# An eleven-stage network of attention, convolution, recurrence and feed-forward layers

A Trainium2 kernel in Tile, and a series of changes to it. Each change is traced through the code, then its result is given.

The kernel keeps 256 tokens of a 1024-wide activation in `self.h` and runs the stages of `PLAN` over it one after another. `Stream` loads weight pieces by DMA and splits each into an F32R high part on ScalarE and a low part on VectorE or GpSimd, and TensorE forms each product with these weights from three matmuls on such parts. PSUM is used as eight one-bank tiles under the tags `A` and `B`, four slots each, so that one side takes new products while the other accumulates a down projection. In `mixer1` the generator `choose` picks 64 keys per query with repeated `dv.max` and `dv.match_replace`, one round per `yield`. No semaphore is written by hand: Tile orders every read and write of a tile as the code traces them, and it frees a slot when the accesses of its tile are finished.

## The inputs

The reference program's inputs, by name, type and shape:

~~~text
x: float32 [1, 256, 1024]
n1_g: float32 [1, 1024]
ffn1_w_in: float32 [1, 1024, 5632]
ffn1_w_out: float32 [1, 2816, 1024]
n2_g: float32 [1, 1024]
w_in: float32 [1, 1024, 4936]
rel_bias: float32 [1, 8, 257]
w_branch_a: float32 [1, 512, 1024]
w_branch_b: float32 [1, 512, 1024]
w_out: float32 [1, 1024, 1024]
n3_g: float32 [1, 1024]
ffn2_w_in: float32 [1, 1024, 5632]
ffn2_w_out: float32 [1, 2816, 1024]
nf_g: float32 [1024]
norm_gains_2: float32 [4, 4, 1024]
sb_w_qkv_2: float32 [2, 1024, 3072]
sb_w_o_2: float32 [2, 1024, 1024]
conv_w_in_2: float32 [1, 1024, 3072]
conv_w_2: float32 [1, 3, 1024]
conv_w_out_2: float32 [1, 1024, 1024]
gla_w_in_2: float32 [1, 1024, 3088]
gla_w_gate_up_2: float32 [1, 16, 512]
gla_b_gate_2: float32 [1, 512]
gla_head_norm_2: float32 [1, 4, 256]
gla_w_o_2: float32 [1, 1024, 1024]
ffn_w_up_2: float32 [4, 1024, 4096]
ffn_w_down_2: float32 [4, 4096, 1024]
~~~

## The kernel

This version passes the check below. Parts that the changes do not touch are left out, as marked.

~~~python
import math
from contextlib import ExitStack
import numpy as np
import concourse.bass as bass
import concourse.tile as tile
from concourse import mybir
from concourse._compat import with_exitstack
F32 = mybir.dt.float32
F32R = mybir.dt.float32r
I32 = mybir.dt.int32
AF = mybir.ActivationFunctionType
OP = mybir.AluOpType
PSUM = bass.MemoryType.PSUM
P = 128
T = 256
KB = 8
D = 1024
FF1 = 2816
EPS = 1e-6
BIG = 1e30
LAT = 0.0
NO_KEY, TAKEN = -3e38, -3.4e38
GLA_SCALE = 128 ** -0.5
V_N1, V_N2, V_N3, V_NF, V_NG, V_CW, V_HN, V_BG = 0, 8, 16, 24, 32, 160, 184, 192
class Stream:
    RAW = 4
    HL = 5
    AHEAD = 3
    def __init__(self, nc, raw, hl, pieces):
        self.nc, self.rawp, self.hlp = nc, raw, hl
        self.pieces = pieces
        self.raw, self.hi, self.lo = {}, {}, {}
        self.loaded = 0
        self.clk, self.ready = 0.0, 0.0
        self.at = {}
        self.mark = 1 << 30
        self.todo = []
        self.half = 0
        self.cur = -1
    def load(self):
        i, h = divmod(self.loaded, 2)
        if i >= len(self.pieces):
            return
        src, (a, b) = self.pieces[i]
        t = self.rawp.tile([P, 1024], F32, name=f"raw{i}_{h}", tag="raw", bufs=self.RAW)
        self.nc.sync.dma_start(t[:, :a // 2 * b].rearrange("p (a b) -> p a b", a=a // 2),
                               src[:, h * a // 2:(h + 1) * a // 2, :])
        self.raw[self.loaded] = t
        self.ready = self.at[self.loaded] = max(self.ready, self.clk + LAT) + 1.5
        self.loaded += 1
    def step(self, eng=None):
# ... lines 52 to 58 left out
        if h == 0:
            self.hi[i] = self.hlp.tile([P, 2048], F32R, name=f"hi{i}", tag="hi", bufs=self.HL)
            self.lo[i] = self.hlp.tile([P, 2048], F32R, name=f"lo{i}", tag="lo", bufs=self.HL)
# ... lines 62 to 66 left out
    def flush(self):
        for lo, raw, hi, eng in self.todo:
            eng.tensor_sub(lo, raw, hi.bitcast(F32))
            self.load()
        self.todo = []
    def first(self, src, x, done):
        nc = self.nc
        raw = {}
        for q in range(4):
            nc.sync.dma_start(x[:, 2 * q:2 * q + 2, :], src[:, 2 * q:2 * q + 2, :])
            for i in range(2):
                w, (a, b) = self.pieces[i]
                if q % 2 == 0:
                    raw[i, q // 2] = self.rawp.tile([P, 1024], F32, name=f"raw{i}_{q // 2}", tag="raw", bufs=self.RAW)
                t = raw[i, q // 2].rearrange("p (a b) -> p a b", b=256)
                nc.sync.dma_start(t[:, 2 * (q % 2):2 * (q % 2) + 2, :b], w[:, 2 * q:2 * q + 2, :])
        self.hi = {i: self.hlp.tile([P, 2048], F32R, name=f"hi{i}", tag="hi", bufs=self.HL) for i in range(2)}
        self.lo = {i: self.hlp.tile([P, 2048], F32R, name=f"lo{i}", tag="lo", bufs=self.HL) for i in range(2)}
        self.loaded = self.half = 4
        self.clk += 7
        for q in range(4):
            for k in (2 * q, 2 * q + 1):
                done(k)
            for i in range(2):
                w, (a, b) = self.pieces[i]
                step = 1 if q == 0 and i == 0 else 2
                ops = []
                for k in range(2 * q, 2 * q + 2, step):
                    r = raw[i, q // 2].rearrange("p (a b) -> p a b", b=256)[:, k % 4:k % 4 + step, :b]
                    hi, lo = (t[i][:, k * b:(k + step) * b].rearrange("p (a b) -> p a b", b=b)
                              for t in (self.hi, self.lo))
                    nc.scalar.copy(hi, r)
                    ops.append((lo, r, hi))
                for lo, r, hi in ops:
                    nc.vector.tensor_sub(lo, r, hi.bitcast(F32))
                if q % 2 == 1:
                    self.load()
    def tick(self, eng=None, n=2):
        self.flush()
        full = 2 * (self.cur + 1 + self.AHEAD)
        for _ in range(n if self.half < full - 2 else 1):
            if self.half < min(full, self.mark) and self.at.get(self.half, 1e9) <= self.clk:
                self.step(eng)
# ... lines 110 to 120 left out
def up_piece(w, c0, n=256):
    return (w[:, c0:c0 + n].rearrange("(k p) c -> p k c", p=P), (KB, n))
def down_piece(w, r0, n=256):
    return (w[r0:r0 + n, :].rearrange("(k p) c -> p k c", p=P), (n // P, D))
class Net:
    def __init__(self, ctx, tc, aps):
        self.tc, self.nc, self.aps = tc, tc.nc, aps
        ep = ctx.enter_context
        self.cp = ep(tc.tile_pool(name="cp", bufs=1))
        self.rawp = ep(tc.tile_pool(name="rawp", bufs=1))
        self.hlp = ep(tc.tile_pool(name="hlp", bufs=1))
        self.xp = ep(tc.tile_pool(name="xp", bufs=1))
        self.tp = ep(tc.tile_pool(name="tp", bufs=1))
        self.ps = ep(tc.tile_pool(name="ps", bufs=1, space=PSUM))
# ... lines 135 to 139 left out
    def nm(self, s):
        self.uid += 1
        return f"{s}_{self.uid}"
    def tmp(self, tag, n=T, dt=F32, bufs=2):
        return self.tp.tile([P, n], dt, name=self.nm(tag), tag=tag, bufs=bufs)
    def stmp(self, tag, n=T, dt=F32, bufs=2):
        return self.sp.tile([P, n], dt, name=self.nm(tag), tag=tag, bufs=bufs)
    def bank(self, other=False):
        tag = "AB"[self.side ^ other]
        return self.ps.tile([P, 512], F32, name=self.nm("bank"), tag=tag, bufs=4)
    def acc_banks(self, other=True):
        return [self.bank(other).rearrange("p (m t) -> p m t", t=T) for _ in range(4)]
    def v2(self, t):
        return t.rearrange("p (m t) -> p m t", t=T)
    def bc(self, s, n=2):
        return s[:, None, :T].to_broadcast([P, n, T])
    def xpair(self, dt=F32R):
        return [self.xp.tile([P, KB, T], dt, name=self.nm(n), tag=n, bufs=2) for n in ("xhi", "xlo")]
    def mm3(self, out, w, wk, x, xk, first, last, skip=False):
        mm = self.nc.tensor.matmul
        mm(out, w[0][wk], x[0][xk], start=first, stop=False, skip_group_check=skip)
        mm(out, w[0][wk], x[1][xk], start=False, stop=False, skip_group_check=skip)
        mm(out, w[1][wk], x[0][xk], start=False, stop=last, skip_group_check=skip)
    def split(self, src, hi, lo, g=None):
        nc = self.nc
        if g is None:
            nc.scalar.copy(hi, src)
            nc.vector.tensor_sub(lo, src, hi.bitcast(F32))
        else:
            nc.scalar.activation(hi, src, AF.Copy, scale=g)
            nc.vector.scalar_tensor_tensor(lo, src, g, hi.bitcast(F32), op0=OP.mult, op1=OP.subtract)
    def up(self, x, evac=None, nblk=2, mid=None):
        w = self.st.use()
        b = self.bank().rearrange("p (m t) -> p m t", t=T)
        for m in range(nblk):
            self.st.tick(n=1 if self.bg else 2)
            for k in range(KB):
                self.mm3(b[:, m, :], w, (slice(None), k, slice(m * P, m * P + P)), x,
                         (slice(None), k), k == 0, k == KB - 1)
            self.st.clk += 2.6
            if mid is not None and m == 0:
                mid()
            self.step(m)
            if m == 0 or evac is None:
                self.st.flush()
        if evac is not None:
            evac(b)
            self.st.flush()
        return b
    def up_kouter(self, x, n=2, blks=(2, 2), hold=False):
        ws = [self.st.use() for _ in range(n)]
        if hold:
            self.st.mark = self.st.loaded
        bs = [self.bank().rearrange("p (m t) -> p m t", t=T) for _ in range(n)]
        mm = self.nc.tensor.matmul
        for k in range(KB):
            for xi, wis in ((0, (0, 1)), (1, (0,))):
                for j in range(n):
                    c = min(P, ws[j][0].shape[2])
                    for m in range(blks[j]):
                        for wi in wis:
                            mm(bs[j][:c, m, :], ws[j][wi][:, k, m * c:m * c + c], x[xi][:, k, :],
                               start=k == 0 and xi == 0 and m == 0 and wi == 0,
                               stop=k == KB - 1 and xi == 1, skip_group_check=True)
            self.st.clk += 0.32 * sum(blks[:n])
            if k % 2 == 1:
                self.st.tick()
        return bs
    def step(self, i):
        if self.bg is not None:
            for _ in range(self.bgn[i]):
                next(self.bg, None)
    def up_tok(self, x, n=T, mid=None):
        w = self.st.use()
        b = self.bank().rearrange("p (j c) -> p j c", j=2)
        for j in range(2):
            js = slice(j * P, j * P + P)
            self.st.tick(n=1 if self.bg else 2)
            for k in range(KB):
                for i, (xi, wi) in enumerate(((0, 0), (0, 1), (1, 0))):
                    self.nc.tensor.matmul(b[:, j, :n], x[xi][:, k, js], w[wi][:, k, :n],
                                          start=k == 0 and i == 0, stop=k == KB - 1 and i == 2)
            self.st.clk += 2.6
            if mid is not None and j == 0:
# ... lines 224 to 227 left out
    def down(self, w, x, acc, first):
        for k in range(2):
            self.st.tick()
            for m in range(KB):
                self.mm3(acc[m // 2][:, m % 2, :], w, (slice(None), k, slice(m * P, m * P + P)), x,
                         (slice(None), k), first and k == 0 and m % 2 == 0, False, skip=True)
            self.st.clk += 2.6
            self.st.flush()
    def down_last(self, wxs, acc, done, first=False, lead=2, mid=None):
        n = len(wxs)
        def part(j, m):
            w, x = wxs[j]
            for k in range(2):
                self.mm3(acc[m // 2][:, m % 2, :], w, (slice(None), k, slice(m * P, m * P + P)), x,
                         (slice(None), k), first and j == 0 and k == 0 and m % 2 == 0,
                         j == n - 1 and k == 1, skip=True)
# ... lines 244 to 246 left out
        for b in range(4):
            for m in (2 * b, 2 * b + 1):
                while ahead < min(KB, m + lead):
                    if mid and ahead == mid[0]:
                        mid[1]()
# ... lines 252 to 259 left out
            else:
                self.st.flush()
    def sumsq(self, m):
        nc = self.nc
        src = self.h[:, m, :]
        if m == 0:
            self.ss = self.tmp("ss", bufs=1)
        sq = self.tmp("sq", bufs=3) if m else self.ss
        if self.early:
            nc.scalar.activation(sq, src, AF.Square)
        else:
            nc.gpsimd.tensor_mul(sq, src, src)
        if m:
            nc.gpsimd.tensor_add(self.ss, self.ss, sq)
    def rstd(self, cols=False):
        nc = self.nc
        self.st.mark = 1 << 30
        b = self.bank(True)
        nc.tensor.matmul(b[:, :T], self.ones, self.ss, start=True, stop=True)
        n = T
        if cols:
            for j in range(2):
                nc.tensor.matmul(b[:, T + j:T + j + 1], self.ss[:, j * P:j * P + P],
                                 self.ones[:, :1], start=True, stop=True)
            n = T + 2
        l = self.tmp("ln", n=T + 2, bufs=1)
        nc.scalar.activation(l[:, :n], b[:, :n], AF.Ln, scale=1.0 / D, bias=self.eps)
        s = self.tmp("rstd", n=T + 2, bufs=1)
        nc.scalar.activation(s[:, :n], l[:, :n], AF.Exp, scale=-0.5)
        return s
    def tables(self, name):
        if self.table != name:
            self.table = name
            self.nc.scalar.preload_act_table_set(name)
    def end_plain(self, wxs, acc, gnext, update, lead=2):
        xn = self.xpair()
        def done(b, ps):
            ms = (2 * b, 2 * b + 1)
            update(self.h[:, 2 * b:2 * b + 2, :], ps)
            for m in ms:
                self.split(self.h[:, m, :], xn[0][:, m, :], xn[1][:, m, :], gnext(m))
            for m in ms:
                self.sumsq(m)
        self.down_last(wxs, acc, done, lead=lead)
        return xn
    def squares(self, sq, b, src, extra=None, first=None):
        nc = self.nc
        if b >= 2:
            s = sq.pop()
            nc.vector.tensor_add(s, s, sq[0])
            sq[0] = s
        if b == 3:
            nc.vector.tensor_add(s[:, :T], s[:, :T], s[:, T:])
            if extra is not None:
                nc.vector.tensor_add(s[:, :T], s[:, :T], extra)
            sq[0] = s[:, :T]
        if first is not None:
            first()
        if b < 3:
            sq.append(self.tmp("sqw", 2 * T))
            nc.scalar.activation(self.v2(sq[-1]), src, AF.Square)
        else:
            for j in range(2):
                sq.append(self.tmp("sq", bufs=3))
                nc.scalar.activation(sq[-1], src[:, j, :], AF.Square)
    def rms_of(self, sq, eps):
        nc = self.nc
        b = self.bank()
        for i, t in enumerate(sq):
            nc.tensor.matmul(b[:, :T], self.ones, t, start=i == 0, stop=i == 2)
        self.st.clk += 4
        r = self.tmp("rpost", bufs=1)
        nc.scalar.activation(r, b[:, :T], AF.Ln, scale=1.0 / D, bias=eps)
        nc.scalar.activation(r, r, AF.Exp, scale=-0.5)
        return r
    def renew(self, xn, gnext, f, out=None):
        nc = self.nc
        def lo(m):
            nc.vector.scalar_tensor_tensor(xn[1][:, m, :], self.h[:, m, :], gnext(m), xn[0][:, m, :].bitcast(F32),
                                           op0=OP.mult, op1=OP.subtract)
            self.sumsq(m)
        for m in range(KB):
            h = self.h[:, m, :]
            f(m)
            if gnext and m < 1:
                nc.vector.tensor_scalar(xn[0][:, m, :], h, gnext(m), None, op0=OP.mult)
            elif gnext:
                nc.scalar.activation(xn[0][:, m, :], h, AF.Copy, scale=gnext(m))
            if out is not None:
                nc.sync.dma_start(out[:, m, :], h)
            if gnext and m >= 1:
                lo(m - 1)
        if gnext:
            lo(KB - 1)
    def end_norm(self, wxs, acc, gpost, gnext, extra=None, lead=2, out=None, mid=None):
        nc = self.nc
        xn = self.xpair() if gnext else None
        sq = []
# ... lines 358 to 360 left out
        def f(m):
            t = self.tmp("t")
            h = self.h[:, m, :]
            nc.vector.scalar_tensor_tensor(t, acc[m // 2][:, m % 2, :], gpost(m), r, op0=OP.mult, op1=OP.mult)
            nc.vector.tensor_add(h, h, t)
# ... lines 366 to 372 left out
        def done(b, ps):
            h = self.h[:, 2 * b:2 * b + 2, :]
            self.squares(sq, b, h, first=lambda: update(h, ps))
        self.down_last(wxs, acc, done)
        r = self.rms_of(sq, self.eps)
        def f(m):
            h = self.h[:, m, :]
            nc.vector.scalar_tensor_tensor(h, h, gnorm(m), r, op0=OP.mult, op1=OP.mult)
        self.renew(xn, gnext, f)
        return xn
    def swiglu(self, x, gnext, gnorm=None):
        nc, st = self.nc, self.st
        NCH = FF1 // T
        sg, p = {}, {}
        def gate(ps):
            g = self.stmp("wide", 2 * T, bufs=3)
            nc.vector.tensor_mul(self.v2(g), ps, self.bc(self.s))
            sg[0] = self.stmp("sg", 2 * T)
            nc.scalar.activation(sg[0], g, AF.Silu)
            nc.gpsimd.tensor_mul(self.v2(sg[0]), self.v2(sg[0]), self.bc(self.s))
        def upp(c):
            p[c] = self.hidden()
            def f(ps):
                u = self.stmp("wide", 2 * T, bufs=3)
                nc.vector.tensor_mul(self.v2(u), ps, self.v2(sg[0]))
                self.split(self.v2(u), *p[c])
            return f
        bs = self.up_kouter(x)
        bs.append(self.up(x))
        self.tables("natural_log_exp_and_others")
        self.s = self.rstd()
        self.tables("silu_and_others")
        gate(bs[0])
        upp(0)(bs[1])
        gate(bs[2])
        acc = self.acc_banks()
        for c in range(1, NCH):
            if c > 1:
                self.up(x, gate)
            self.up(x, upp(c))
            if c >= 2:
                self.down(st.use(), p[c - 2], acc, c == 2)
        def update(h, ps):
            nc.vector.scalar_tensor_tensor(h, ps, 0.5, h, op0=OP.mult, op1=OP.add)
        wx = [(st.use(), p[NCH - 2]), (st.use(), p[NCH - 1])]
        if gnorm is None:
            return self.end_plain(wx, acc, gnext, update)
        return self.end_final(wx, acc, update, gnorm, gnext)
    def hidden(self):
        return [self.sp.tile([P, 2, T], F32R, name=self.nm("p"), tag="p" + s, bufs=4) for s in ("hi", "lo")]
    def relu2(self, x, gpost, gnext, out=None):
        nc, st = self.nc, self.st
        NCH = 16
        p = {}
        def evac(c):
            p[c] = self.hidden()
            def f(ps):
                r = self.stmp("wide", 2 * T, bufs=3)
                nc.scalar.activation(self.v2(r), ps, AF.Relu)
                q = self.stmp("sg", 2 * T)
                nc.vector.tensor_mul(q, r, r)
                self.split(self.v2(q), *p[c])
            return f
# ... lines 436 to 439 left out
        for c in range(2, NCH):
            self.up(x, evac(c))
            self.down(st.use(), p[c - 2], acc, c == 2)
            if c == 3:
                b = self.bank()
                nc.tensor.matmul(b[:, :T], self.ones, self.ss, start=True, stop=True)
                v = self.stmp("v2")
                nc.vector.tensor_scalar(v, b[:, :T], 1.0 / D, EPS, op0=OP.mult, op1=OP.add)
# ... lines 448 to 451 left out
    def conv(self, x, gpost, gnext):
# ... lines 453 to 455 left out
        def c_ev(j, ps):
            cu[j] = self.stmp("wide", 2 * T, bufs=3)
            nc.vector.tensor_mul(self.v2(cu[j]), ps, self.bc(self.s2))
        def u_ev(j, ps):
            hp[j] = self.sp.tile([P, 2, T + 2], F32, name=self.nm("hp"), tag="hp", bufs=2)
# ... lines 461 to 471 left out
        def b_ev(j, ps):
            t = self.stmp("wide", 2 * T, bufs=3)
            nc.vector.tensor_mul(self.v2(t), ps, self.v2(hp[j]))
            js = slice(2 * j, 2 * j + 2)
            self.split(self.v2(t), y[0][:, js, :], y[1][:, js, :])
        bs = self.up_kouter(x, hold=True)
        self.tables("natural_log_exp_and_others")
        def mid():
            self.s = self.rstd()
            self.s2 = self.stmp("s2")
            nc.vector.tensor_mul(self.s2, self.s[:, :T], self.s[:, :T])
            c_ev(0, bs[0])
            u_ev(0, bs[1])
# ... lines 485 to 496 left out
    def vec(self, base):
        return lambda m: self.vecs[:, base + m:base + m + 1]
    def stick(self, x, gpost, gnext):
        nc, st = self.nc, self.st
        mm = nc.tensor.matmul
        G = 3 * 2 * T
        tri = self.sp.tile([P, P], F32, name=self.nm("tri"), tag="tri")
        ntri = self.sp.tile([P, P], F32R, name=self.nm("ntri"), tag="ntri")
        none = self.sp.tile([P, P], F32R, name=self.nm("none"), tag="none")
        cap = self.sp.tile([P, T], F32, name=self.nm("cap"), tag="cap")
# ... lines 507 to 509 left out
        nc.vector.tensor_copy(ntri, tri)
        nc.vector.tensor_scalar(none, self.ones, -1.0, None, op0=OP.mult)
        nc.gpsimd.memset(cap, BIG)
        nc.gpsimd.affine_select(cap, cap, pattern=[[1, T]], base=0, channel_multiplier=-1,
# ... lines 514 to 518 left out
        def qk(j, b, d, c):
            d[j] = self.sp.tile([P, 2, T], F32, name=self.nm("qk"), tag="q" if d is q else "k", bufs=2)
            nc.vector.scalar_tensor_tensor(d[j], b, c, self.bc(self.s), op0=OP.mult, op1=OP.mult)
        def val(j, b):
            v[j] = self.sp.tile([P, 2, T], F32, name=self.nm("v"), tag="v", bufs=2)
            for i in range(2):
                nc.scalar.activation(v[j][:, i, :], b[:, i, :], AF.Copy, scale=self.s[:, T + i:T + i + 1])
        def scores(j, bank):
            z[j] = zs = [bank() for _ in range(4)]
            for i in range(2):
                for e in range(2):
# ... lines 530 to 537 left out
            hi = self.sp.tile([P, G], F32R, name=self.nm("sphi"), tag="sphi")
            lo = self.sp.tile([P, G], F32R, name=self.nm("splo"), tag="splo")
            zm = self.sp.tile([P, G], F32, name=self.nm("zm"), tag="zm")
            a = self.sp.tile([P, G], F32, name=self.nm("za"), tag="za")
            sp[j] = hi, lo
            for i in range(4):
# ... lines 544 to 552 left out
                nc.scalar.activation(a[:, c], a[:, c], AF.Exp, scale=-1.0)
                nc.scalar.activation(a[:, c], a[:, c], AF.Ln, bias=self.ones[:, :1])
            for i in range(3):
                c = slice(i * 2 * T, (i + 1) * 2 * T)
                nc.vector.scalar_tensor_tensor(a[:, c], zm[:, c], 0.0, a[:, c], op0=OP.max, op1=OP.add)
                self.split(a[:, c], hi[:, c], lo[:, c])
        def suffix(j):
            zs, G2 = z[j], 2 * T
            for i in (2, 3, 0, 1):
                for n, t in enumerate(sp[j]):
                    mm(zs[i][:, :G2 if i < 2 else T], ntri, t[:, part[i]], start=False, stop=n == 1,
                       skip_group_check=True)
            for i in range(2):
                for n, t in enumerate(sp[j]):
                    mm(zs[i].rearrange("p (h q) -> p h q", h=2)[:, :, P:], none,
                       t[:, part[2 + i]].rearrange("p (h q) -> p h q", h=2),
                       start=False, stop=n == 1, skip_group_check=True)
            w[j] = self.sp.tile([P, G], F32, name=self.nm("w"), tag="za")
            for i in (2, 3, 0, 1):
# ... lines 572 to 576 left out
        def weigh(j):
            b = self.bank().rearrange("p (i t) -> p i t", i=2)
            for i in range(2):
                for e in range(2):
                    r = slice(64 * e, 64 * e + 64)
                    c = slice(64 * (2 * i + e), 64 * (2 * i + e) + 64)
                    h = 2 * e + i
                    mm(b[r, i, :], v[j][:, 0, c], w[j][:, h * T:h * T + T], start=True, stop=False)
                    mm(b[r, i, P:], v[j][:, 1, c], w[j][:, 4 * T + h * P:4 * T + h * P + P], start=False, stop=True)
            js = slice(2 * j, 2 * j + 2)
            self.split(b, o[0][:, js, :], o[1][:, js, :])
        bs = self.up_kouter(x, hold=True)
        self.tables("natural_log_exp_and_others")
        def mid():
            self.s = self.rstd(cols=True)
            qk(0, bs[0], q, 0.125)
            qk(0, bs[1], k, 1.0)
        bs.append(self.up_tok(x, mid=mid))
        val(0, bs[2])
        att = lambda: self.bank(True)
        scores(0, att)
        for j in range(1, 4):
# ... lines 599 to 603 left out
            scores(j, att)
        acc = self.acc_banks(False)
        self.side ^= 1
        oj = lambda j: [t[:, 2 * j:2 * j + 2, :] for t in o]
        self.down(st.use(), oj(0), acc, True)
        self.down(st.use(), oj(1), acc, False)
        suffix(3)
        wx = [(st.use(), oj(2)), (st.use(), oj(3))]
        xn = self.end_norm(wx, acc, gpost, gnext, lead=8, mid=(6, lambda: weigh(3)))
        return xn
    def gla(self, x, gpost, gnext):
        nc, st, sp = self.nc, self.st, self.sp
        mm = nc.tensor.matmul
        t4 = lambda n, dt=F32: sp.tile([P, 4, T], dt, name=self.nm(n), tag=n)
        gup = sp.tile([16, 4, P], F32, name=self.nm("gup"), tag="gup")
        nc.gpsimd.dma_start(gup, self.aps["gla_w_gate_up_2"])
        mask = sp.tile([P, 8, P], mybir.dt.uint8, name=self.nm("mask"), tag="mask")
        one = sp.tile([P, T], F32, name=self.nm("one"), tag="one")
        nc.gpsimd.memset(one, 1.0)
        qk, cum, v = sp.tile([P, 4, 2, T], F32, name=self.nm("qk"), tag="qk"), t4("cum"), {}
        k, q = qk[:, :, 0, :], qk[:, :, 1, :]
        o, g = [t.rearrange("p (h d) t -> p h d t", d=2) for t in self.xpair(F32)]
        rr = sp.tile([P, 4, T], F32, name=self.nm("rr"), tag="rr")
        S = {}
        stage = o.rearrange("p h d t -> p (h d t)")[:, :8 * P].rearrange("p (n t) -> p n t", t=P)
        nc.gpsimd.dma_start(stage, self.aps["gla_mask"])
        def qk_ev(t, j, b, c):
            nc.vector.scalar_tensor_tensor(t[:, 2 * j:2 * j + 2, :], b, c, self.bc(self.s), op0=OP.mult, op1=OP.mult)
        def gates(b):
            al = sp.tile([16, T], F32, name=self.nm("al"), tag="al")
            nc.vector.tensor_mul(al, b[:16, :T], self.s[:16, :T])
            yield
            for i in range(2):
                c = self.bank(True)
                d = self.v2(c)
                for e in range(2):
# ... lines 640 to 647 left out
                nc.scalar.activation(a, a, AF.Exp, scale=-1.0)
                nc.scalar.activation(a, a, AF.Ln, bias=self.ones[:, :1])
                nc.vector.scalar_tensor_tensor(a, n, 0.0, a, op0=OP.max, op1=OP.add)
                for e in range(2):
                    h = 2 * i + e
                    nc.vector.tensor_tensor_scan(cum[:, h, :], one, a[:, e * T:e * T + T], 0.0, op0=OP.mult, op1=OP.add)
        def level(h, B):
# ... lines 655 to 663 left out
            a = qk[:, h, 0, :]
            kq_in = bass.AP(tensor=a.tensor, offset=a.offset, ap=[list(a.ap[0]), [2 * B, n], [T + B, 2], [1, B]])
            nc.vector.tensor_mul(K, E, kq_in)
            return kq
        LV = (64, 32, 16, 8, 4, 2, 1)
        def scores(h, i, ops, bank):
            b = bank[i % 2].rearrange("p (n t) -> p n t", t=P)
            for n in range(2):
                for t in range(2):
# ... lines 673 to 678 left out
            if i == 0:
                S[h] = sp.tile([P, 3, P], F32, name=self.nm("S"), tag="S", bufs=2)
# ... lines 681 to 684 left out
        def heads(banks):
            todo = [(h, i) for h in range(4) for i in range(5)]
            ops = {}
            def prep(n):
                if n < len(todo):
                    h, i = todo[n]
                    if i < 4:
                        ops[h, i] = [level(h, B) for B in LV[2 * i:2 * i + 2]]
                    else:
                        ops[h, i] = level(h, P)
            def finish(h):
                mm(banks[3][:, :T], self.ones, sq[h][:, :T], start=True, stop=True)
                r = rr[:, h, :]
                nc.scalar.activation(r, banks[3][:, :T], AF.Ln, scale=1.0 / T, bias=self.eps)
                nc.scalar.activation(r, r, AF.Exp, scale=-0.5)
# ... lines 700 to 704 left out
            for n, (h, i) in enumerate(todo):
# ... lines 706 to 710 left out
                if i == 4:
# ... lines 712 to 716 left out
                    for d in range(2):
                        c = slice(d * P, d * P + P)
                        mm(b[:, d, :], v[h][:, 0, c], S[h][:, :2, :], start=True, stop=False)
                        mm(b[:, d, P:], v[h][:, 1, c], S[h][:, 2, :], start=False, stop=True)
                    nc.scalar.copy(o[:, h, :, :], b)
                    sq[h] = self.tmp("sqw", 2 * T)
# ... lines 723 to 728 left out
        def val(j):
            b = self.up_tok(x)
            v[j] = sp.tile([P, 2, T], F32, name=self.nm("v"), tag="v", bufs=4)
            for i in range(2):
                nc.scalar.activation(v[j][:, i, :], b[:, i, :], AF.Copy, scale=self.s[:, T + i:T + i + 1])
        def gate(j):
            b = self.up(x)
            nc.vector.tensor_mul(g[:, j, :, :], b, self.bc(self.s))
# ... lines 737 to 744 left out
        b = self.up(x)
        banks = [self.bank(True) for _ in range(4)]
        bg = heads(banks)
        next(bg)
# ... lines 749 to 762 left out
        def out(j, yj):
            for d in range(2):
                t = o[:, j, d, :]
                hn = self.vecs[:, V_HN + 2 * j + d:V_HN + 2 * j + d + 1]
                nc.vector.scalar_tensor_tensor(t, t, hn, rr[:, j, :], op0=OP.mult, op1=OP.mult)
                nc.vector.tensor_mul(t, t, g[:, j, d, :])
            self.split(o[:, j, :, :], *yj)
# ... lines 770 to 772 left out
        y0 = [sp.tile([P, 2, T], F32R, name=self.nm("y0"), tag="v", bufs=4) for _ in range(2)]
        out(0, y0)
        gate(3)
        nc.scalar.activation(g[:, 3, :, :], g[:, 3, :, :], AF.Silu)
        acc = self.acc_banks(False)
        self.side ^= 1
        y = self.xpair()
# ... lines 780 to 787 left out
    def mixer1(self, x, gnext):
        nc, st, sp, aps = self.nc, self.st, self.sp, self.aps
        mm, dv = nc.tensor.matmul, nc.vector
        cst = sp.tile([P, 2 * P + 2 * T], F32, name=self.nm("cst"), tag="cst")
        nc.gpsimd.dma_start(cst, aps["rope"])
        ident, rot = cst[:, :P], cst[:, P:2 * P]
        cs, sn = cst[:, 2 * P:2 * P + T], cst[:, 2 * P + T:]
        big = lambda dt=F32: sp.tile([P, 4, T], dt, name=self.nm("big"), tag="big", bufs=7)
        qi, kikb, raw = big(), sp.tile([P, 2, T], F32, name=self.nm("kikb"), tag="kikb"), {}
        vw = sp.tile([P, 2, 136], F32, name=self.nm("vw"), tag="vw")
        ga = gb = None
        def rope_in(key, b):
            raw[key] = b, self.stmp("raw", 2 * T, bufs=3)
            nc.scalar.copy(self.v2(raw[key][1]), b)
        def rope_out(key, out, c):
            r = raw.pop(key)[1]
            b = self.bank()
            mm(b, rot, r, start=True, stop=True)
            dv.scalar_tensor_tensor(out, self.v2(r), c, self.bc(cs), op0=OP.mult, op1=OP.mult)
            dv.scalar_tensor_tensor(self.v2(r), self.v2(b), c, self.bc(sn), op0=OP.mult, op1=OP.mult)
            dv.tensor_add(out, out, self.v2(r))
        wk = [sp.tile([P, n], F32, name=self.nm("wk"), tag=f"wk{i}") for i, n in enumerate((P, T))]
        m8 = sp.tile([P, 2, 8], F32, name=self.nm("m8"), tag="m8")
        def index(j, banks):
            b0, b1 = banks[0], banks[1]
            for e in range(2):
                r = slice(64 * e, 64 * e + 64)
                mm(banks[2 * e][:, :T], qi[r, j, P:], kikb[r, 0, :], start=True, stop=True, skip_group_check=True)
                mm(banks[2 * e + 1][:, :P], qi[r, j, :P], kikb[r, 0, :P], start=True, stop=True)
            for e in range(2):
                h = 2 * j + e
                for i, n in ((1, T), (0, P)):
                    t = self.stmp("pt", P + T, bufs=3)[:, :n]
                    nc.scalar.activation(t, banks[2 * e + 1 - i][:, :n], AF.Relu, scale=0.125)
                    w = vw[:, i, P + h:P + h + 1]
                    if h == 0:
                        dv.tensor_scalar(wk[i], t, w, None, op0=OP.mult)
                    else:
                        dv.scalar_tensor_tensor(wk[i], t, w, wk[i], op0=OP.mult, op1=OP.add)
        def choose():
            dv.memset(wk[0][:64, 64:], NO_KEY)
            dv.memset(wk[1][:64, 192:], NO_KEY)
            for _ in range(8):
                for i in range(2):
                    dv.max(m8[:, i, :], wk[i])
                    dv.match_replace(out=wk[i], in_to_replace=m8[:, i, :], in_values=wk[i], imm_value=TAKEN)
                yield
            for i in range(2):
                dv.tensor_scalar(wk[i], wk[i], NO_KEY * 1.1, -BIG, op0=OP.is_gt, op1=OP.mult)
        def attend(banks, oa, ob, kq, bias, vals):
            n = 16
            p, pt, sums = {}, {}, {}
            for i in range(n + 3):
                next(ch, None)
                if i < n:
                    q, k = kq(i)
                    b = banks[i % 2]
                    mm(b[:, :P], q[:, :P], k[:, :P], start=True, stop=True, skip_group_check=True)
                    mm(b[:, P:P + T], q[:, P:], k, start=False, stop=True, skip_group_check=True)
                if 0 <= i - 2 < n:
                    t = banks[2]
                    a = p.pop(i - 2)
                    for c in range(3):
                        nc.tensor.transpose(t[:, c * P:c * P + P], a[:, c * P:c * P + P], ident)
                    pt[i - 2] = self.stmp("pt", P + T, bufs=3)
                    nc.scalar.copy(pt[i - 2], t[:, :P + T])
                if 0 <= i - 3:
                    h = i - 3
                    v0, v1 = vals(h)
                    a = pt.pop(h)
                    b = self.v2(banks[3])[half(h % 2), h // 2 % 2, :]
                    mm(b, v0, a[:, :T], start=True, stop=False, skip_group_check=True)
                    mm(b[:, P:], v1, a[:, T:], start=False, stop=True, skip_group_check=True)
                    if h % 4 == 3:
                        hs = slice(h % 8 // 2 - 1, h % 8 // 2 + 1)
# ... lines 863 to 883 left out
        def load_bias(h):
            if h < 8:
                bt[h] = sp.tile([P, P + T], F32, name=self.nm("bias"), tag="bias", bufs=3)
                nc.gpsimd.dma_start(bt[h], aps["rel_bias"][h])
        def bias_a(h):
            load_bias(h + 2)
            b = bt.pop(h)
            nc.gpsimd.memset(b[:64, 64:P], -BIG)
            nc.gpsimd.memset(b[:64, P + 192:], -BIG)
            return b[:, :P], b[:, P:]
# ... lines 894 to 910 left out
        va = sp.tile([P, 2, 512], F32, name=self.nm("va"), tag="big", bufs=7)
# ... lines 912 to 915 left out
        def q_ev(t, j, b, c):
            dv.scalar_tensor_tensor(t[:, 2 * j:2 * j + 2, :], b, c, self.bc(self.s), op0=OP.mult, op1=OP.mult)
# ... lines 918 to 920 left out
        q_ev(qa, 0, b, 0.125)
        banks = [self.bank(True) for _ in range(4)]
        def idx():
            for j in range(4):
                index(j, banks)
                yield
# ... lines 927 to 946 left out
        def tanh():
            if late:
                nc.scalar.activation(late[0], late[0], AF.Tanh, scale=0.5)
                late.pop()
# ... lines 951 to 965 left out
        self.down_last([(st.use(), two(oa, 0)), (st.use(), two(oa, 1))], pa, lambda b, ps: None, first=True, lead=8)
        pb = self.acc_banks(False)
        def merge(b, ps):
            bs = slice(2 * b, 2 * b + 2)
            for g, q in ((ga, pa[b]), (gb, ps)):
                dv.scalar_tensor_tensor(g[:, bs, :], g[:, bs, :], 1.0, q, op0=OP.add, op1=OP.mult)
            dv.tensor_add(ga[:, bs, :], ga[:, bs, :], gb[:, bs, :])
            self.split(ga[:, bs, :], mg[0][:, bs, :], mg[1][:, bs, :])
# ... lines 974 to 977 left out
        def update(h, ps):
            dv.scalar_tensor_tensor(h, ps, 0.5, h, op0=OP.mult, op1=OP.add)
        return self.end_plain([(st.use(), two(mg, j)) for j in (2, 3)], acc, gnext, update, lead=4)
    def pieces(self, plan):
        a = self.aps
        L = []
# ... lines 984 to 992 left out
        def rel(wu, wd):
            for c in range(16):
                L.append(up_piece(wu, c * T))
                if c >= 2:
                    L.append(down_piece(wd, (c - 2) * T))
            for c in (14, 15):
                L.append(down_piece(wd, c * T))
        def cnv(wi, wo):
            for j in range(4):
                for o in (D, 2 * D, 0):
                    L.append(up_piece(wi, o + j * T))
                if 1 <= j < 3:
                    L.append(down_piece(wo, (j - 1) * T))
            for j in (2, 3):
                L.append(down_piece(wo, j * T))
        def stick(wi, wo):
            for j in range(4):
                for o in (0, D, 2 * D):
                    L.append(up_piece(wi, o + j * T))
            for j in range(4):
                L.append(down_piece(wo, j * T))
# ... lines 1014 to 1023 left out
        def mix(wi, wa, wb, wo):
# ... lines 1025 to 1030 left out
            for w in (wa, wb, wo):
                for j in range(w.shape[0] // T):
                    L.append(down_piece(w, j * T))
        for s in plan:
            if s == "m1":
                mix(a["w_in"], a["w_branch_a"], a["w_branch_b"], a["w_out"])
            elif s == "f1":
                swi(a["ffn1_w_in"], a["ffn1_w_out"])
            elif s == "f2":
                swi(a["ffn2_w_in"], a["ffn2_w_out"])
            elif s[:2] == "ff":
                rel(a["ffn_w_up_2"][int(s[2])], a["ffn_w_down_2"][int(s[2])])
            elif s == "cv":
                cnv(a["conv_w_in_2"], a["conv_w_out_2"])
            elif s == "gl":
                gla(a["gla_w_in_2"], a["gla_w_low"], a["gla_w_o_2"])
            elif s[:2] == "sb":
                stick(a["sb_w_qkv_2"][int(s[2])], a["sb_w_o_2"][int(s[2])])
        return L
    def run(self, plan):
        nc, a = self.nc, self.aps
        self.ones = self.cp.tile([P, P], F32, name="ones")
        nc.vector.memset(self.ones, 1.0)
        self.eps = self.cp.tile([P, 1], F32, name="eps")
        nc.vector.memset(self.eps, EPS)
        self.tables("natural_log_exp_and_others")
        self.vecs = self.cp.tile([P, a["vecs"].shape[1]], F32, name="vecs")
        nc.sync.dma_start(self.vecs, a["vecs"])
        self.h = self.cp.tile([P, KB, T], F32, name="h")
        self.st = Stream(nc, self.rawp, self.hlp, self.pieces(plan))
        out = a["out"].rearrange("(k p) t -> p k t", p=P)
        ng = lambda i, j: self.vec(V_NG + 8 * (4 * i + j))
        pre = {"f1": self.vec(V_N1), "m1": self.vec(V_N2), "f2": self.vec(V_N3), "sb0": ng(0, 0), "ff0": ng(0, 2),
               "cv": ng(1, 0), "ff1": ng(1, 2), "gl": ng(2, 0), "ff2": ng(2, 2), "sb1": ng(3, 0), "ff3": ng(3, 2)}
        post = {"sb0": ng(0, 1), "ff0": ng(0, 3), "cv": ng(1, 1), "ff1": ng(1, 3), "gl": ng(2, 1), "ff2": ng(2, 3),
                "sb1": ng(3, 1), "ff3": ng(3, 3)}
        x = self.xpair()
        warm = self.bank(False)
        for _ in range(8):
            nc.tensor.matmul(warm[:, :P], self.ones, self.ones, start=True, stop=True)
        self.early = False
        def split(m):
            self.sumsq(m)
            src, g = self.h[:, m, :], pre[plan[0]](m)
            if m > 0:
                return self.split(src, x[0][:, m, :], x[1][:, m, :], g)
            nc.vector.tensor_scalar(x[0][:, m, :], src, g, None, op0=OP.mult)
            nc.vector.scalar_tensor_tensor(x[1][:, m, :], src, g, x[0][:, m, :].bitcast(F32),
                                           op0=OP.mult, op1=OP.subtract)
        self.st.first(a["xT"].rearrange("(k p) t -> p k t", p=P), self.h, split)
        for i, s in enumerate(plan):
            nxt = pre[plan[i + 1]] if i + 1 < len(plan) else None
            self.early = nxt is not None and plan[i + 1][:2] != "ff"
            last = {"out": out} if nxt is None else {}
            with self.tc.tile_pool(name=self.nm("sp"), bufs=1) as self.sp:
                if s in ("f1", "f2"):
                    x = self.swiglu(x, nxt, self.vec(V_NF) if s == "f2" else None)
                elif s == "m1":
                    x = self.mixer1(x, nxt)
                elif s[:2] == "ff":
                    x = self.relu2(x, post[s], nxt, **last)
                elif s == "cv":
                    x = self.conv(x, post[s], nxt)
                elif s[:2] == "sb":
                    x = self.stick(x, post[s], nxt)
                elif s == "gl":
                    x = self.gla(x, post[s], nxt)
        if s[:2] != "ff":
            nc.sync.dma_start(out, self.h)
PLAN = ("f1", "m1", "f2", "sb0", "ff0", "cv", "ff1", "gl", "ff2", "sb1", "ff3")
@with_exitstack
def tile_kernel(ctx: ExitStack, tc: tile.TileContext, plan=PLAN, **aps):
    Net(ctx, tc, aps).run(plan)
def rope_constants():
    f = np.float32
    d = np.arange(P) % 64
    freq = np.power(f(500000.0), -np.arange(0, 16, 2, dtype=f) / f(16)).astype(f)
    ang = np.arange(T, dtype=f)[None, :] * freq[:, None]
    on = (d < 16)[:, None]
    cos = np.where(on, np.cos(ang)[d % 8], f(1))
    sin = np.where(on, np.sin(ang)[d % 8], f(0))
    rot = np.zeros((P, P), f)
    for p in range(P):
        if d[p] < 8:
            rot[p + 8, p] = -1
        elif d[p] < 16:
            rot[p - 8, p] = 1
    return np.concatenate([np.eye(P, dtype=f), rot, cos, sin], axis=1).astype(f)
# ... lines 1119 to 1154 left out
def kernel(**inputs):
    import concourse.bacc as bacc
    from concourse.bass_utils import run_bass_kernel_spmd
    nc = bacc.Bacc("TRN2", target_bir_lowering=False, num_devices=1)
    arrays, aps = {}, {}
    for name, a in host_inputs(inputs).items():
        arrays["in_" + name] = a
        aps[name] = nc.dram_tensor("in_" + name, a.shape, mybir.dt.from_np(a.dtype), kind="ExternalInput").ap()
    aps["out"] = nc.dram_tensor("out_0_dram", (D, T), F32, kind="ExternalOutput").ap()
# ... lines 1164 to 1168 left out
~~~

## The check

Each version is built for the chip and then run in the instruction-level simulator with its race detector on. The run must end, and the outputs must be finite and agree with the reference within bounds. A version can fail by a data race (a PSUM bank conflict among them), a semaphore race, a deadlock, NaN or inf, wrong values, a read of memory that it has not written, or a refusal by the build. The simulator fills memory that was never written with NaN and refuses most reads of bytes that still belong to an earlier tile. Tile gives a tile its slot at its first write; tiles of one tag take their slots in the order in which the code first writes them, while other ready work may be reordered; a deadlock over slots is found when the kernel is built.

## Change 1, to the kernel above

~~~diff
--- before.py
+++ after.py
@@ -827,7 +827,7 @@
         def choose():
             dv.memset(wk[0][:64, 64:], NO_KEY)
             dv.memset(wk[1][:64, 192:], NO_KEY)
-            for _ in range(8):
+            for _ in range(12):
                 for i in range(2):
                     dv.max(m8[:, i, :], wk[i])
                     dv.match_replace(out=wk[i], in_to_replace=m8[:, i, :], in_values=wk[i], imm_value=TAKEN)
@@ -1066,7 +1066,7 @@
                 "sb1": ng(3, 1), "ff3": ng(3, 3)}
         x = self.xpair()
         warm = self.bank(False)
-        for _ in range(8):
+        for _ in range(12):
             nc.tensor.matmul(warm[:, :P], self.ones, self.ones, start=True, stop=True)
         self.early = False
         def split(m):
~~~

The change raises the rounds in `choose` from 8 to 12 and the warm-up matmuls in `run` from 8 to 12. Two things are to be checked: whether the extra matmuls into `warm` leave its bank reusable by later tiles of its tag, and whether the entries that `choose` marks `TAKEN` in each row of `wk` are exactly the keys the reference keeps.

The bank still comes from `self.bank(False)`, one of four slots of its tag. The twelve matmuls are its accessors, each is closed by `start=True, stop=True`, and the slot is free after the twelfth. The next tiles of the tag, the two `bs` of `up_kouter` and the banks of `up`, each begin with a matmul whose `start` is true, so the 128.0 left behind is not added to. This place holds.

In `choose`, `dv.memset(wk[0][:64, 64:], NO_KEY)` blocks 64 of the 128 columns in rows 0 to 63. One round takes the eight largest entries of a row, so the eight rounds of the kernel above take 64, which in those rows is every real key. Rounds nine to twelve find only `NO_KEY` = -3e38 there, and `dv.match_replace` writes `TAKEN` over such entries. In the other rows they take the keys ranked 65 to 96.

The closing `dv.tensor_scalar` compares with `NO_KEY * 1.1` = -3.3e38. `TAKEN` = -3.4e38 fails `OP.is_gt` and becomes 0, so blocked and unselected keys are attended, and the outputs are wrong.

Verdict: it gives wrong values.

Result: the version gave wrong values.

~~~text
output 0 (1, 256, 1024): relative error 1.567e-01 (under 2e-2 is asked for); farthest at (0, 92, 770): 0.7096734046936035 for 3.1319873332977295
~~~

## Change 2, to the kernel above

~~~diff
--- before.py
+++ after.py
@@ -827,7 +827,7 @@
         def choose():
             dv.memset(wk[0][:64, 64:], NO_KEY)
             dv.memset(wk[1][:64, 192:], NO_KEY)
-            for _ in range(8):
+            for _ in range(11):
                 for i in range(2):
                     dv.max(m8[:, i, :], wk[i])
                     dv.match_replace(out=wk[i], in_to_replace=m8[:, i, :], in_values=wk[i], imm_value=TAKEN)
~~~

The change raises the loop in `choose` from 8 to 11 rounds of `dv.max` and `dv.match_replace` on `wk[0]` and `wk[1]`. Two things are to be checked: whether the three added `yield` steps still let the closing `tensor_scalar` precede every use of `wk` as a mask, and whether each row ends with `TAKEN` in exactly the positions the reference selects.

Eleven rounds hold eleven `yield` steps, so `ch` needs twelve resumptions before its closing `dv.tensor_scalar` has been issued. `attend` runs `for i in range(n + 3)` with `n = 16` and calls `next(ch, None)` on each of the 19 trips, so the closing step is reached. It is traced after the last `dv.match_replace` on the same `wk`, and Tile keeps that order. What it produces rests on which entries are `TAKEN` by then.

The memset on `wk[0][:64, 64:]` leaves 64 real keys in each of rows 0 to 63. The kernel above takes 8 × 8 = 64 entries, which is exactly those keys. In rounds nine, ten and eleven the largest entry left in such a row is `NO_KEY` = -3e38, since `TAKEN` = -3.4e38 is lower, so `dv.match_replace` marks blocked columns. Rows with more real keys lose those ranked 65 to 88 as well.

Against -3.3e38, every `TAKEN` entry becomes 0 and every other one -1e30. Queries 0 to 63 now see blocked keys and the others see 88 instead of 64, so the outputs are wrong.

Verdict: it gives wrong values.

Result: the version gave wrong values.

~~~text
output 0 (1, 256, 1024): relative error 1.433e-01 (under 2e-2 is asked for); farthest at (0, 93, 823): 0.07606709003448486 for -2.197225332260132
~~~

## Change 3, to the kernel above

~~~diff
--- before.py
+++ after.py
@@ -398,6 +398,9 @@
                 self.split(self.v2(u), *p[c])
             return f
         bs = self.up_kouter(x)
+        if self.begin:
+            for m in range(KB):
+                self.sumsq(m)
         bs.append(self.up(x))
         self.tables("natural_log_exp_and_others")
         self.s = self.rstd()
@@ -1065,12 +1068,12 @@
         post = {"sb0": ng(0, 1), "ff0": ng(0, 3), "cv": ng(1, 1), "ff1": ng(1, 3), "gl": ng(2, 1), "ff2": ng(2, 3),
                 "sb1": ng(3, 1), "ff3": ng(3, 3)}
         x = self.xpair()
-        warm = self.bank(False)
+        self.early = plan[0][:2] != "ff"
+        self.begin = True
+        warm = self.bank(True)
         for _ in range(8):
             nc.tensor.matmul(warm[:, :P], self.ones, self.ones, start=True, stop=True)
-        self.early = False
         def split(m):
-            self.sumsq(m)
             src, g = self.h[:, m, :], pre[plan[0]](m)
             if m > 0:
                 return self.split(src, x[0][:, m, :], x[1][:, m, :], g)
@@ -1081,6 +1084,10 @@
         for i, s in enumerate(plan):
             nxt = pre[plan[i + 1]] if i + 1 < len(plan) else None
             self.early = nxt is not None and plan[i + 1][:2] != "ff"
+            if i > 0:
+                self.begin = False
+            elif plan[0] == "f1":
+                self.early = True
             last = {"out": out} if nxt is None else {}
             with self.tc.tile_pool(name=self.nm("sp"), bufs=1) as self.sp:
                 if s in ("f1", "f2"):
~~~

The change moves the first `sumsq` calls from `split` to `swiglu` after `up_kouter`, under a new flag `self.begin`, sets `self.early` for that stage, and takes `warm` from `self.bank(True)`. Two things are to be checked: whether `self.ss` holds the full sum over `self.h` before the first `rstd` reads it, and whether `self.begin` is set and cleared so that no other stage repeats those sums.

`self.h` is filled by the DMAs of `first`, and `up_kouter` reads `x` and the weights but writes nothing into `self.h`. The new loop then calls `sumsq(m)` for m from 0 to 7. At m = 0 a fresh `self.ss` receives the first square. The seven others go through the three `sq` slots and are added by `nc.gpsimd.tensor_add(self.ss, self.ss, sq)`, each slot being free again after its add. `self.s = self.rstd()` is traced later, after `bs.append(self.up(x))`, so the matmul on `self.ss` waits for all eight terms.

`self.begin = True` is set in `run` before the stage loop. Trip 0 is `f1`, which enters `swiglu` with it set. Trip 1 executes `self.begin = False`, so `f2` on trip 2 skips the loop and uses the sums that the stage before it left. `self.early` is true for trip 0 by either assignment, since `plan[1]` is `m1`, and `split` no longer calls `sumsq` before that. The `warm` tile under the other tag is accessed by its eight matmuls only and is then released.

Verdict: it passes the check.

Result: the version passed the check.

## Change 4, to the kernel above

~~~diff
--- before.py
+++ after.py
@@ -1065,8 +1065,8 @@
         post = {"sb0": ng(0, 1), "ff0": ng(0, 3), "cv": ng(1, 1), "ff1": ng(1, 3), "gl": ng(2, 1), "ff2": ng(2, 3),
                 "sb1": ng(3, 1), "ff3": ng(3, 3)}
         x = self.xpair()
-        warm = self.bank(False)
-        for _ in range(8):
+        warm = self.bank(True)
+        for _ in range(11):
             nc.tensor.matmul(warm[:, :P], self.ones, self.ones, start=True, stop=True)
         self.early = False
         def split(m):
~~~

The change takes the warm-up bank from `self.bank(True)` instead of `self.bank(False)` and issues 11 matmuls into it instead of 8. Two things are to be checked: whether the tag chosen by `self.side ^ other` has a slot for `warm` that is freed for the banks requested later, and whether every warm-up matmul is a closed group whose result nothing else reads.

`bank` computes `"AB"[self.side ^ other]`, so `True` picks the other of two tags, each with `bufs=4` one-bank slots. In the first `swiglu` that tag next serves `b = self.bank(True)` in `rstd` and then the four tiles of `acc_banks`, which makes six tiles for four slots. At worst `warm`, `b` and the first two accumulators fill them. The third accumulator then needs the slot of `warm`, which is released after the eleventh matmul, and the fourth needs that of `b`, released after the `AF.Ln` activation has read it. Neither release depends on an accumulator, so the waits form no circle.

All eleven matmuls carry `start=True, stop=True` and write `warm[:, :P]`, each overwriting the last with 128.0. The local name `warm` appears in `run` only in its assignment and that loop. The accumulator that inherits the bank opens with `first and k == 0 and m % 2 == 0` true; the Trainium skill's PSUM page states that such a first matmul clears the written-bits of the whole bank. The stale 128.0 is therefore overwritten and enters no sum.

Verdict: it passes the check.

Result: the version passed the check.

## Change 5, to the kernel above

~~~diff
--- before.py
+++ after.py
@@ -827,7 +827,7 @@
         def choose():
             dv.memset(wk[0][:64, 64:], NO_KEY)
             dv.memset(wk[1][:64, 192:], NO_KEY)
-            for _ in range(8):
+            for _ in range(9):
                 for i in range(2):
                     dv.max(m8[:, i, :], wk[i])
                     dv.match_replace(out=wk[i], in_to_replace=m8[:, i, :], in_values=wk[i], imm_value=TAKEN)
~~~

The change raises the loop in `choose` from 8 to 9 rounds, so that eight more entries per row of `wk[0]` and `wk[1]` are replaced by `TAKEN`. Two things are to be checked: whether each row's `TAKEN` entries are the reference's selected keys, including rows with positions set to `NO_KEY`, and whether `ch` completes its `tensor_scalar` step before `wk` is read as a mask.

`choose` writes `NO_KEY` = -3e38 into `wk[0][:64, 64:]`, which leaves 64 real keys of 128 columns in each of rows 0 to 63. A round takes a row's eight largest entries and replaces them by `TAKEN` = -3.4e38. The eight rounds of the kernel above take 64, so in those rows every real key is taken and every blocked column keeps `NO_KEY`. The ninth round finds `NO_KEY` as the largest value left there and marks blocked columns. In rows 64 to 127, and in `wk[1]`, it marks the keys ranked 65 to 72.

Nine `yield` steps mean ten resumptions to issue the closing `dv.tensor_scalar`, and the loop of `attend` alone resumes `ch` 19 times, so the step is reached. It follows the ninth `dv.match_replace` on the same tiles in Tile's order.

That step keeps -1e30 where an entry exceeds `NO_KEY * 1.1` = -3.3e38 and gives 0 to every `TAKEN` entry. Queries in rows 0 to 63 therefore attend to blocked keys, and the other rows weigh 72 keys instead of 64. The outputs are wrong.

Verdict: it gives wrong values.

Result: the version gave wrong values.

~~~text
output 0 (1, 256, 1024): relative error 9.287e-02 (under 2e-2 is asked for); farthest at (0, 24, 826): -2.131333827972412 for -0.6222817301750183
~~~
